# A change to a kernel

A Trainium2 kernel in Tile for eight cores. Each change is traced through the code before it is run; then its result is given, and at the end why.

## The inputs

From the reference program:

~~~python
D_MODEL = 2048
BATCH = 1
SEQ = 512
DEPTH = 1
CHUNK = 64
QBLOCK = 128
FOX_HEADS = 16
FOX_HEAD_DIM = 64
FOX_WIDTH = FOX_HEADS * FOX_HEAD_DIM
MLA_HEADS = 8
MLA_NOPE_DIM = 128
MLA_ROPE_DIM = 64
MLA_V_DIM = 128
MLA_Q_LORA = 512
MLA_KV_LORA = 256
MLA_QK_DIM = MLA_NOPE_DIM + MLA_ROPE_DIM
MLA_WIDTH = MLA_HEADS * MLA_V_DIM
ROPE_THETA = 10000.0
D_FF = 4 * D_MODEL
LN_EPS = 1e-5
RMS_EPS = 1e-6
N_ADA = 6
IN_SPLITS = (3 * FOX_WIDTH, FOX_HEADS, MLA_Q_LORA, MLA_KV_LORA, MLA_ROPE_DIM, D_MODEL, D_MODEL)
D_IN = sum(IN_SPLITS)
kernel_name = 'hybrid_fox_mla_sqrelu_block'
_drawn_inputs = setup_float32
def setup_float32(seed: int = 0) -> dict:
    key = jax.random.key(0)
    ks = jax.random.split(key, 24)
    beta = (8.0 * DEPTH) ** -0.25
    f32 = jnp.float32
    def nrm(k, shape, fan_in, mult=1.0):
        return jax.random.normal(k, shape, f32) * (fan_in ** -0.5) * mult
    def gain(k, shape):
        return 1.0 + 0.02 * jax.random.normal(k, shape, f32)
    def bias(k, shape):
        return 0.02 * jax.random.normal(k, shape, f32)
    return {
        'x': jax.random.normal(ks[0], (BATCH, SEQ, D_MODEL), f32),
        'c': jax.random.normal(ks[1], (BATCH, D_MODEL), f32),
        'w_ada': nrm(ks[2], (DEPTH, D_MODEL, N_ADA * D_MODEL), D_MODEL),
        'b_ada': bias(ks[3], (DEPTH, N_ADA * D_MODEL)),
        'w_in': nrm(ks[4], (DEPTH, D_MODEL, D_IN), D_MODEL),
        'b_forget': jax.random.uniform(ks[5], (DEPTH, FOX_HEADS), f32, minval=1.0, maxval=5.0),
        'g_q_norm': gain(ks[6], (DEPTH, MLA_Q_LORA)),
        'w_q_up': nrm(ks[7], (DEPTH, MLA_Q_LORA, MLA_HEADS * MLA_QK_DIM), MLA_Q_LORA),
        'g_kv_norm': gain(ks[8], (DEPTH, MLA_KV_LORA)),
        'w_kv_up': nrm(ks[9], (DEPTH, MLA_KV_LORA, MLA_HEADS * (MLA_NOPE_DIM + MLA_V_DIM)), MLA_KV_LORA),
        'w_branch_fox': nrm(ks[10], (DEPTH, FOX_WIDTH, D_MODEL), FOX_WIDTH),
        'w_branch_mla': nrm(ks[11], (DEPTH, MLA_WIDTH, D_MODEL), MLA_WIDTH),
        'w_out': nrm(ks[12], (DEPTH, D_MODEL, D_MODEL), D_MODEL, beta),
        'ln1_g': gain(ks[13], (DEPTH, D_MODEL)),
        'ln1_b': bias(ks[14], (DEPTH, D_MODEL)),
        'w_mlp_up': nrm(ks[15], (DEPTH, D_MODEL, D_FF), D_MODEL),
        'w_mlp_down': nrm(ks[16], (DEPTH, D_FF, D_MODEL), D_FF, beta),
        'ln2_g': gain(ks[17], (DEPTH, D_MODEL)),
        'ln2_b': bias(ks[18], (DEPTH, D_MODEL)),
    }
def setup_float32(seed=0):
    import zlib
    import numpy as np
    out = dict(_drawn_inputs(seed))
    spreads = {}
    factors = {'g_q_norm': 8.0,
     'w_q_up': 3.512,
     'g_kv_norm': 8.0,
     'ln1_g': 2.758,
     'ln1_b': 2.81,
     'ln2_g': 2.83,
     'ln2_b': 2.843}
    for name, (base, spread) in spreads.items():
        noise = np.random.default_rng([zlib.crc32(name.encode()), seed]).standard_normal(out[name].shape)
        drawn = base * np.exp(spread * noise) if base else spread * noise
        out[name] = __import__('jax').numpy.asarray(drawn.astype(out[name].dtype))
    for name, factor in factors.items():
        out[name] = (out[name] * factor).astype(out[name].dtype)
    return out
def setup_inputs():
    return {k: jnp.asarray(v).astype(jnp.bfloat16) for k, v in setup_float32(0).items()}
~~~

## The kernel

This version passes the check below.

~~~python
import math
import numpy as np
import ml_dtypes
from concourse import bass, mybir
F32 = mybir.dt.float32
BF = mybir.dt.bfloat16
ACT = mybir.ActivationFunctionType
ALU = mybir.AluOpType
AX = mybir.AxisListType
GROUPS = [list(range(8))]
ALL = ("core_a", "core_b", "hbm")
P = 128
D = 2048
S = 512
ALPHA = 2.0 ** 0.25
LN_EPS = 1e-5
RMS_EPS = 1e-6
CW = 106
MLA_SCALE = 192.0 ** -0.5
def input_shard_spec():
    return {
        "x": (None, None, ALL),
        "w_q_up": (None, None, ALL),
        "w_kv_up": (None, None, ALL),
        "w_branch_fox": (None, None, ALL),
        "w_branch_mla": (None, None, ALL),
        "w_out": (None, None, ALL),
        "w_mlp_up": (None, None, ALL),
        "w_mlp_down": (None, ALL, None),
        "ln1_g": (None, ALL),
        "ln1_b": (None, ALL),
        "ln2_g": (None, ALL),
        "ln2_b": (None, ALL),
    }
def _const_tables():
    bf = ml_dtypes.bfloat16
    ident = np.eye(P, dtype=np.float32)
    q = np.arange(P)[:, None]
    k = np.arange(P)[None, :]
    mask_f = np.where(k <= q, 0.0, -1e30)
    mask_m = np.where(k // 64 <= q // 64, 0.0, -1e30)
    g = CW * np.arange(8)[:, None] + np.arange(P)[None, :]
    valid = np.arange(P)[None, :] < CW
    isq = ((g >= 16) & (g < 528) & valid).astype(np.float32)
    iskv = ((g >= 528) & (g < 784) & valid).astype(np.float32)
    mats = [ident, mask_f, mask_m]
    sel = np.zeros((P, P), np.float32)
    rot = np.zeros((P, P), np.float32)
    for i in range(64):
        p = 528 + 256 + i - 7 * CW
        for h in (0, 64):
            sel[p, h + i] = 1.0
            if i >= 32:
                rot[p, h + i - 32] = -1.0
            else:
                rot[p, h + i + 32] = 1.0
    mats += [sel, rot]
    pos = np.arange(S, dtype=np.float32)
    inv = (10000.0 ** (-np.arange(0, 64, 2, dtype=np.float32) / 64)).astype(np.float32)
    ang = inv[:, None] * pos[None, :]
    cos = np.concatenate([np.cos(ang)] * 2, 0)
    sin = np.concatenate([np.sin(ang)] * 2, 0)
    tabs = np.stack([np.concatenate([cos, cos], 0), np.concatenate([sin, sin], 0), np.concatenate([cos, sin], 0)], 1)
    return (
        np.ascontiguousarray(np.stack(mats, 1)).astype(bf),
        np.ascontiguousarray(tabs).astype(bf),
        np.eye(16, dtype=np.float32),
        np.ascontiguousarray(np.stack([isq.T, iskv.T], 2)[:CW]).astype(bf),
        np.ones((8 * CW,), bf),
    )
def kernel(tc, ins, outs):
    nc = tc.nc
    mats_np, tabs_np, eye16_np, own_np, one_np = _const_tables()
    mats_d = nc.inline_tensor(mats_np, name="mats")
    tabs_d = nc.inline_tensor(tabs_np, name="tabs")
    eye_d = nc.inline_tensor(eye16_np, name="eye16")
    own_d = nc.inline_tensor(own_np, name="own")
    one_d = nc.inline_tensor(one_np, name="onevec")
    gcat = nc.dram_tensor("gcat", [8 * CW], BF)
    out = outs[0]
    with tc.sbuf_pool(name="main", bufs=1) as MP, tc.psum_pool(name="ps", bufs=1) as PS:
        def ring(shape, dtype, name):
            return MP.tile(shape, dtype, name=name, tag="w", bufs=20)
        def vring(shape, dtype, name):
            return MP.tile(shape, dtype, name=name, tag="v", bufs=7)
        def gbuf(name):
            return MP.tile([P, 8, 512], BF, name=name, tag="g8", bufs=4)
        def t(shape, dtype, name, bufs=1, tag=None):
            return MP.tile(shape, dtype, name=name, tag=tag or name, bufs=bufs)
        def f2(shape, dtype, name):
            return MP.tile(shape, dtype, name=name, tag="f2", bufs=8)
        def psA(shape, dtype=F32, name="psa"):
            return PS.tile(shape, dtype, name=name, tag="A", bufs=4)
        def psS(shape, dtype=F32, name="pss"):
            return PS.tile(shape, dtype, name=name, tag="S", bufs=2)
        def psT(shape, dtype=BF, name="pst"):
            return PS.tile(shape, dtype, name=name, tag="T", bufs=2)
        def exchange(dst, src, stream=None, **kw):
            with tc.collective(replica_groups=GROUPS, shared_outs=[dst], sems=1, stream=stream) as cc:
                (recv,) = cc.sems
                inc = cc.remote_dma_broadcast_einops(dst, src, remote_sem=recv, **kw)
                cc.wait_inc(recv, inc, acquire=[dst])
        mm = nc.tensor.matmul
        V = nc.vector
        A = nc.scalar
        GP = nc.gpsimd
        EN = mybir.EngineType
        A.preload_act_table_set("natural_log_exp_and_others")
        pid = nc.sync.partition_id()
        paced = []
        def wload(dst, src, eng=None):
            d = (eng or nc.sync).dma_start(out=dst, in_=src)
            depth = 4 if len(paced) < 5 else 3 if len(paced) < 12 else 2
            if len(paced) >= depth:
                tc.add_manual_dep(d.ins, paced[-depth].ins.name,
                                  mybir.DependencyInfo(mybir.DependencyClass.Sync, mybir.DependencyReason.DATA), reason="paced load")
            paced.append(d)
            return d
        def load_ada(v):
            tiles = []
            src = ins["w_ada"][0, :, bass.ds(pid * 256 + v * D, 256)].rearrange("(p k) c -> p k c", k=16)
            for h in range(2):
                a = ring([P, 8, 256], BF, f"ada{v}_{h}")
                wload(a[:], src[:, 8 * h:8 * h + 8, :])
                tiles.append(a)
            return tiles
        held = {}
        def load_win(col, width, name):
            wt = ring([P, 16, width], BF, name)
            held[name] = wload(wt[:], ins["w_in"][0, :, bass.ds(col, width)].rearrange("(k p) c -> p k c", p=P))
            return wt
        ada = {}
        ms_region = tc.manual_schedule(engines={EN.SP, EN.PE, EN.DVE, EN.Activation})
        ms_region.__enter__()
        mats = t([P, 5, P], BF, "mats_sb")
        A.dma_start(out=mats[:, 0:1, :], in_=mats_d[:, 0:1, :])
        ident = mats[:, 0, :]
        xo = t([P, 4, 256], BF, "xo")
        A.dma_start(out=xo[:], in_=ins["x"][0].rearrange("(b p) d -> p b d", p=P))
        cT = t([P, 16], BF, "cT")
        A.dma_start(out=cT[:], in_=ins["c"][0, :].rearrange("(p k) -> p k", p=P))
        rows = t([8, 256], BF, "rows")
        GP.dma_start(out=gcat[0:16], in_=one_d[0:16])
        GP.dma_start(out=gcat[784:848], in_=one_d[784:848])
        GP.dma_start(out=gcat[16:528], in_=ins["g_q_norm"][0, :])
        GP.dma_start(out=gcat[528:784], in_=ins["g_kv_norm"][0, :])
        ada[1] = load_ada(1)
        nc.sync.dma_start(out=rows[0:6, :], in_=ins["b_ada"][0].rearrange("(v d) -> v d", v=6)[:, bass.ds(pid * 256, 256)])
        nc.sync.dma_start(out=rows[6:7, :], in_=ins["ln1_g"][:, :])
        nc.sync.dma_start(out=rows[7:8, :], in_=ins["ln1_b"][:, :])
        wc = load_win(pid * CW + 3072, CW, "wc")
        ada[0] = load_ada(0)
        held["ada0"] = paced[-2]
        bfor = t([16, 1], BF, "bfor")
        nc.sync.dma_start(out=bfor[:], in_=ins["b_forget"][0, :].unsqueeze(1))
        own = t([CW, 1, 2], BF, "own")
        nc.sync.dma_start(out=own[:], in_=own_d[:, bass.ds(pid, 1), :])
        gown = t([CW, 1], BF, "gown")
        nc.sync.dma_start(out=gown[:], in_=gcat[bass.ds(pid * CW, CW)].unsqueeze(1))
        onehot = t([P, 2], F32, "onehot")
        nc.sync.dma_start(out=onehot[64:80, :], in_=eye_d[:, bass.ds(pid * 2, 2)])
        nc.sync.dma_start(out=onehot[96:112, :], in_=eye_d[:, bass.ds(pid * 2, 2)])
        wk = load_win(pid * P + 1024, P, "wk")
        wq = load_win(pid * P, P, "wq")
        wv = load_win(pid * P + 2048, P, "wv")
        nc.sync.dma_start(out=mats[:, 1:5, :], in_=mats_d[:, 1:5, :])
        ones_bf = t([P, P], BF, "ones_bf")
        V.memset(ones_bf[:], 1.0)
        epsc = t([P, 2], F32, "epsc")
        V.memset(epsc[:, 0:1], LN_EPS)
        V.memset(epsc[:, 1:2], LN_EPS / ALPHA ** 2)
        ones_row = f2([16, S], F32, "ones_row")
        V.memset(ones_row[:], 1.0)
        qa = [t([112, S], BF, f"qa{h}") for h in range(2)]
        ka = [t([112, S], BF, f"ka{h}") for h in range(2)]
        for h in range(2):
            GP.memset(qa[h][64:96, :], 0.0)
            GP.memset(ka[h][64:96, :], 0.0)
        wqu = t([P, 5, 256], BF, "wqu")
        wkv = t([P, 4, 256], BF, "wkv")
        GP.memset(wqu[:, 0, :], 0.0)
        GP.memset(wkv[:, 0, :], 0.0)
        GP.memset(wkv[:, 3, :], 0.0)
        th = t([P, 16], F32, "th")
        A.activation(th[:], cT[:], ACT.Exp, scale=-1.0)
        sc = t([P, 16], F32, "sc")
        V.tensor_scalar(out=sc[:], in0=th[:], scalar1=1e30, scalar2=1.0, op0=ALU.min, op1=ALU.add)
        V.reciprocal(sc[:], sc[:])
        V.tensor_tensor(out=sc[:], in0=sc[:], in1=cT[:], op=ALU.mult)
        scb = t([P, 16, 2], BF, "scb")
        V.tensor_copy(scb[:, :, 0], sc[:])
        V.tensor_tensor(out=scb[:, :, 1], in0=sc[:], in1=scb[:, :, 0], op=ALU.subtract)
        xt = t([P, 2, S], BF, "xt")
        xps = []
        for j in range(2):
            xp = psT([P, S], BF, "xp")
            for b in range(4):
                nc.tensor.transpose(out=xp[:, b * P:(b + 1) * P], in_=xo[:, b, j * P:(j + 1) * P], identity=ident)
            xps.append(xp)
        def mod_cols(vs, name):
            ps = psS([P, len(vs), 2, 2], F32, name + "p")
            for i, v in enumerate(vs):
                for j in range(2):
                    for k in range(16):
                        mm(ps[:, i, j, :], ada[v][k // 8][:, k % 8, j * P:(j + 1) * P], scb[:, k, :], start=k == 0, stop=k == 15)
            sums = t([P, len(vs), 2], F32, name)
            V.tensor_reduce(out=sums[:], in_=ps[:], axis=AX.X, op=ALU.add)
            return sums
        vps = psS([P, 2, 8], BF, "vps")
        for j in range(2):
            nc.tensor.transpose(out=vps[:, j, :], in_=rows[:, j * P:(j + 1) * P], identity=mats[0:8, 0, 0:8])
        vec = t([P, 2, 8], F32, "vec")
        V.tensor_copy(vec[:], vps[:])
        xT = []
        def send_x(j):
            V.tensor_copy(xt[:, j, :], xps[j][:])
            xg = gbuf(f"xT{j}")
            exchange(xg[:], xt[:, j, :], stream=f"h{j}", repeat="R p f -> S p R f")
            xT.append(xg)
        def send_mod(v, name):
            mps = mod_cols((v,), f"mod{v}")
            ms = t([P, 2], F32, f"ms{v}")
            last = V.scalar_tensor_tensor(out=ms[:], in0=mps[:, 0, :], scalar=float(v), in1=vec[:, :, v], op0=ALU.add, op1=ALU.add)
            g = t([P, 8, 2], F32, f"mg{v}")
            exchange(g[:], ms[:], stream="st", repeat="R p f -> S p R f")
            return g, last
        send_x(0)
        mgs, last = send_mod(1, "scale")
        tc.add_manual_dep(held["ada0"].ins, last.ins.name,
                          mybir.DependencyInfo(mybir.DependencyClass.Sync, mybir.DependencyReason.DATA), reason="exchanges first")
        send_x(1)
        gof = t([CW, 1], F32, "gof")
        V.tensor_copy(gof[:], gown[:])
        whi = ring([P, 16, CW], BF, "whi")
        wlo = ring([P, 16, CW], BF, "wlo")
        pc = psA([P, S], name="pc")
        pk = psA([P, S], name="pk")
        pq = psA([P, S], name="pq")
        DTS = [2 * r + j for j in range(2) for r in range(8)]
        def split_w(j, q):
            ds4 = slice(8 * q + j, 8 * q + 8, 2)
            wf = f2([P, 4, CW], F32, "wf")
            V.tensor_tensor(out=wf[:], in0=wc[:, ds4, :], in1=mgs[:, 4 * q:4 * q + 4, j:j + 1].broadcast_to([P, 4, CW]), op=ALU.mult)
            A.copy(whi[:, ds4, :], wf[:])
            V.tensor_tensor(out=wlo[:, ds4, :], in0=wf[:], in1=whi[:, ds4, :], op=ALU.subtract)
        def c_part(j, rs=range(8)):
            for r in rs:
                dt = 2 * r + j
                mm(pc[0:CW, :], whi[:, dt, :], xT[j][:, r, :], start=dt == 0, stop=False)
                mm(pc[0:CW, :], wlo[:, dt, :], xT[j][:, r, :], start=False, stop=dt == 15)
        uT = [vring([P, 4, S], BF, f"uT{j}") for j in range(4)]
        def U(dt):
            return uT[2 * (dt % 2) + dt // 8][:, dt // 2 % 4, :]
        def make_u(j, q):
            for r in range(4 * q, 4 * q + 4):
                dt = 2 * r + j
                s1 = mgs[:, r, j:j + 1]
                s2 = mgh[:, r, j:j + 1]
                if r % 4 < 2:
                    V.tensor_scalar(out=U(dt), in0=xT[j][:, r, :], scalar1=s1, scalar2=s2, op0=ALU.mult, op1=ALU.add)
                else:
                    A.activation(U(dt), xT[j][:, r, :], ACT.Identity, bias=s2, scale=s1)
        def kq_part(w, p, j):
            for r in range(8):
                dt = 2 * r + j
                mm(p[:], w[:, dt, :], U(dt), start=dt == 0, stop=dt == 15)
        wks = [f2([P, 8, P], BF, f"wks{j}") for j in range(2)]
        def scale_wk(j):
            for q in range(2):
                V.tensor_tensor(out=wks[j][:, 4 * q:4 * q + 4, :], in0=wk[:, 8 * q + j:8 * q + 8:2, :],
                                in1=mgs[:, 4 * q:4 * q + 4, j:j + 1].broadcast_to([P, 4, P]), op=ALU.mult)
        def k_part(j):
            for r in range(8):
                mm(pk[:], wks[j][:, r, :], xT[j][:, r, :], start=j + r == 0, stop=j * r == 7)
        def shift_bias(w, n, name):
            bp = psS([P, 2], F32, name + "p")
            for dt in range(16):
                mm(bp[0:n, :], w[:, dt, :], shl[:, dt // 2, dt % 2, :], start=dt == 0, stop=dt == 15)
            b = t([n, 1], F32, name)
            V.tensor_reduce(out=b[:], in_=bp[0:n, :], axis=AX.X, op=ALU.add)
            return b
        split_w(0, 0)
        split_w(0, 1)
        split_w(1, 0)
        split_w(1, 1)
        c_part(0)
        c_part(1, range(0, 4))
        mgh, _ = send_mod(0, "shift")
        c_part(1, range(4, 8))
        scale_wk(0)
        scale_wk(1)
        shl = t([P, 8, 2, 2], BF, "shl")
        V.tensor_copy(shl[:, :, :, 0], mgh[:])
        V.tensor_tensor(out=shl[:, :, :, 1], in0=mgh[:], in1=shl[:, :, :, 0], op=ALU.subtract)
        make_u(0, 0)
        k_part(0)
        cb = shift_bias(wc, CW, "cb")
        cv = f2([CW, S], F32, "cv")
        V.tensor_scalar(out=cv[:], in0=pc[0:CW, :], scalar1=cb[:], scalar2=gof[:], op0=ALU.add, op1=ALU.mult)
        chi = t([CW, S], BF, "cs")
        A.copy(chi[:], cv[:])
        clo = t([CW, S], BF, "rkv")
        V.tensor_tensor(out=clo[:], in0=cv[:], in1=chi[:], op=ALU.subtract)
        csq = f2([CW, S], BF, "csq")
        A.activation(csq[:], pc[0:CW, :], ACT.Square, bias=cb[:])
        cgh = gbuf("cgh")
        cgl = gbuf("cgl")
        exchange(cgh[0:CW], chi[:], stream="h0", repeat="R p f -> S p R f")
        make_u(0, 1)
        rsp = psS([P, 4, 2], F32, "rsp")
        for b in range(4):
            mm(rsp[:, b, :], csq[:, b * P:(b + 1) * P], own[:, 0, :], start=True, stop=True)
        rss = t([P, 8], F32, "rss")
        V.tensor_copy(rss[:], rsp[:].rearrange("p a b -> p (a b)"))
        rsg = t([P, 8, 8], F32, "rsg")
        exchange(rsg[:], rss[:], stream="st", repeat="R p f -> S p R f")
        exchange(cgl[0:CW], clo[:], stream="h1", repeat="R p f -> S p R f")
        k_part(1)
        kb = shift_bias(wk, P, "kb")
        make_u(1, 0)
        make_u(1, 1)
        kq_part(wq, pq, 0)
        kq_part(wq, pq, 1)
        for h in range(2):
            for base in (64, 96):
                GP.tensor_copy(qa[h][base:base + 16, :], onehot[base:base + 16, h:h + 1].broadcast_to([16, S]))
        nc.sync.dma_start(out=wqu[16:CW, 0, 0:192], in_=ins["w_q_up"][0, 0:90, :])
        nc.sync.dma_start(out=wqu[0:CW, 1:4, 0:192], in_=ins["w_q_up"][0, 90:408, :].rearrange("(r p) c -> p r c", p=CW))
        nc.sync.dma_start(out=wqu[0:104, 4, 0:192], in_=ins["w_q_up"][0, 408:512, :])
        nc.sync.dma_start(out=wkv[104:CW, 0, :], in_=ins["w_kv_up"][0, 0:2, :])
        nc.sync.dma_start(out=wkv[0:CW, 1:3, :], in_=ins["w_kv_up"][0, 2:214, :].rearrange("(r p) c -> p r c", p=CW))
        nc.sync.dma_start(out=wkv[0:42, 3, :], in_=ins["w_kv_up"][0, 214:256, :])
        tabs = t([P, 3, S], BF, "tabs_sb")
        nc.sync.dma_start(out=tabs[:], in_=tabs_d[:])
        wg = []
        for s in range(2):
            src = ins["w_in"][0, :, bass.ds(pid * 256 + 3920 + s * D, 256)].rearrange("(k p) c -> p k c", p=P)
            for h in range(2):
                w = ring([P, 8, 256], BF, f"wg{s}_{h}")
                wload(w[:], src[:, 8 * h:8 * h + 8, :])
                wg.append(w)
        bc4 = t([P, 5, 256], BF, "bc4")
        for i, nme in enumerate(("ln1_g", "ln1_b", "ln2_g", "ln2_b")):
            nc.sync.dma_start(out=bc4[:, i, :], in_=ins[nme][0, :].partition_broadcast(P))
        nc.sync.dma_start(out=bc4[:, 4, :], in_=ins["b_ada"][0, bass.ds(pid * 256 + 5 * D, 256)].partition_broadcast(P))
        wbr = []
        for nme in ("w_branch_fox", "w_branch_mla"):
            w = ring([P, 8, 256], BF, nme)
            wload(w[:], ins[nme][0].rearrange("(k p) c -> p k c", p=P))
            wbr.append(w)
        wo = []
        for h in range(2):
            w = ring([P, 8, 256], BF, f"wo{h}")
            wload(w[:], ins["w_out"][0, h * 1024:(h + 1) * 1024, :].rearrange("(k p) c -> p k c", p=P))
            wo.append(w)
        for v in (2, 4, 3, 5):
            ada[v] = load_ada(v)
        w1 = []
        for h in range(8):
            w = ring([P, 2, 1024], BF, f"w1_{h}")
            wload(w[:], ins["w_mlp_up"][0, h * 256:(h + 1) * 256, :].rearrange("(k p) c -> p k c", p=P))
            w1.append(w)
        w2 = []
        for h in range(8):
            w = ring([P, D], BF, f"w2_{h}")
            held[f"w2_{h}"] = wload(w[:], ins["w_mlp_down"][0, h * P:(h + 1) * P, :])
            w2.append(w)
        tg = [vring([P, 4, 256], F32, f"tg{h}") for h in range(2)]
        gps = {}
        def gates_mm(half, s, j, part=None):
            hs = slice(half * 256, half * 256 + 256)
            if j == 0 and not part:
                gps[half, s] = psA([P, 2, 256], name="gp")
            gp = gps[half, s]
            for dt in range(16) if part is None else range(8 * part, 8 * part + 8):
                mm(gp[:, j, :], wg[2 * s + dt // 8][:, dt % 8, j * P:(j + 1) * P], U(dt)[:, hs],
                   start=dt == 0, stop=dt == 15)
        def gates_act(half, s):
            ge = f2([P, 2, 256], F32, "ge")
            A.activation(ge[:], gps[half, s][:], ACT.Exp, scale=-1.0)
            V.tensor_scalar(out=ge[:], in0=ge[:], scalar1=1e18, scalar2=None, op0=ALU.min)
            A.activation(ge[:], ge[:], ACT.Ln, bias=1.0)
            A.activation(tg[half][:, 2 * s:2 * s + 2, :], ge[:], ACT.Exp, scale=-1.0)
        def gates(half, s):
            gates_mm(half, s, 0)
            gates_mm(half, s, 1)
            gates_act(half, s)
        nbf = t([16, 1], F32, "nbf")
        V.tensor_scalar(out=nbf[:], in0=bfor[:], scalar1=-1.0, scalar2=None, op0=ALU.mult)
        fy = f2([16, S], F32, "fy")
        V.tensor_scalar(out=fy[:], in0=cgh[0:16, 0, :], scalar1=-1.0, scalar2=nbf[:], op0=ALU.mult, op1=ALU.add)
        fa = f2([16, S], F32, "fa")
        A.activation(fa[:], fy[:], ACT.Abs)
        A.activation(fa[:], fa[:], ACT.Exp, scale=-1.0)
        A.activation(fa[:], fa[:], ACT.Ln, bias=1.0)
        for h in range(2):
            V.tensor_scalar(out=ka[h][0:64, :], in0=pk[64 * h:64 * h + 64, :], scalar1=kb[64 * h:64 * h + 64, :], scalar2=None, op0=ALU.add)
        for h in range(2):
            A.activation(qa[h][0:64, :], pq[64 * h:64 * h + 64, :], ACT.Copy, scale=0.125)
        pv = psA([P, 4, P], name="pv")
        for b in range(4):
            for dt in range(16):
                mm(pv[:, b, :], U(dt)[:, b * P:(b + 1) * P], wv[:, dt, :], start=dt == 0, stop=dt == 15)
        rtot = t([P, 4, 2], F32, "rtot")
        V.tensor_reduce(out=rtot[:].rearrange("p a b -> p (a b)"), in_=rsg[:].rearrange("p r f -> p f r"), axis=AX.X, op=ALU.add)
        V.tensor_scalar(out=rtot[:, :, 0], in0=rtot[:, :, 0], scalar1=1.0 / (512 * MLA_SCALE ** 2),
                        scalar2=RMS_EPS / MLA_SCALE ** 2, op0=ALU.mult, op1=ALU.add)
        V.tensor_scalar(out=rtot[:, :, 1], in0=rtot[:, :, 1], scalar1=1.0 / 256, scalar2=RMS_EPS, op0=ALU.mult, op1=ALU.add)
        rroot = t([P, 4, 2], F32, "rroot")
        A.activation(rroot[:], rtot[:], ACT.Ln)
        A.activation(rroot[:], rroot[:], ACT.Exp, scale=-0.5)
        rhi = t([P, 4, 2], BF, "rhi")
        V.tensor_copy(rhi[:], rroot[:])
        rlo = t([P, 4, 2], F32, "rlo")
        V.tensor_tensor(out=rlo[:], in0=rroot[:], in1=rhi[:], op=ALU.subtract)
        for n, r0, r1 in ((CW, 0, 4), (104, 4, 5)):
            A.activation(wqu[0:n, r0:r1, 192:224], wqu[0:n, r0:r1, 160:192], ACT.Copy, scale=-1.0)
            A.copy(wqu[0:n, r0:r1, 224:256], wqu[0:n, r0:r1, 128:160])
        V.scalar_tensor_tensor(out=fa[:], in0=fy[:], scalar=0.0, in1=fa[:], op0=ALU.max, op1=ALU.add)
        fc = f2([16, S], F32, "fc")
        V.tensor_tensor_scan(out=fc[:], data0=ones_row[:], data1=fa[:], initial=0.0, op0=ALU.mult, op1=ALU.add)
        gates_mm(0, 0, 0)
        gates_mm(0, 0, 1)
        rbc = {}
        for i in (1, 0):
            rp = psA([P, S], name="rp")
            for e, root in enumerate((rroot, rlo)):
                dgr = f2([P, 4, P], BF, "dgr")
                for b in range(4):
                    V.tensor_scalar(out=dgr[:, b, :], in0=ident, scalar1=root[:, b, i:i + 1], scalar2=None, op0=ALU.mult)
                mm(rp[:], ones_bf[:], dgr[:].rearrange("p a b -> p (a b)"), start=e == 0, stop=e == 1)
            rb = f2([P, S], F32, "rb")
            A.copy(rb[:], rp[:])
            rbc[i] = rb
        rq, rkv = rbc[0], rbc[1]
        vf = t([P, 4, P], BF, "vf")
        V.tensor_copy(vf[:], pv[:])
        fh = t([16, S], BF, "fh")
        V.tensor_copy(fh[:], fc[:])
        for h in range(2):
            V.tensor_copy(ka[h][64:80, :], fh[:])
        fl = t([16, S], BF, "fl")
        V.tensor_tensor(out=fl[:], in0=fc[:], in1=fh[:], op=ALU.subtract)
        for h in range(2):
            V.tensor_copy(ka[h][96:112, :], fl[:])
        tabq = f2([P, S], F32, "tabq")
        V.tensor_tensor(out=tabq[:], in0=rq[:], in1=tabs[:, 2, :], op=ALU.mult)
        gates_act(0, 0)
        def hilo(ps, scale_bc, name):
            full = f2([P, S], F32, name + "f")
            V.tensor_tensor(out=full[:], in0=ps[:], in1=scale_bc[:], op=ALU.mult)
            hi = t([P, S], BF, name)
            A.copy(hi[:], full[:])
            lo = t([P, S], BF, name + "l")
            V.tensor_tensor(out=lo[:], in0=full[:], in1=hi[:], op=ALU.subtract)
            return hi, lo
        pkn = psA([P, S], name="pkn")
        for i, src in enumerate((cgh, cgl)):
            for r in range(4):
                mm(pkn[:], wkv[0:CW, r, 0:P], src[0:CW, 4 + r, :], start=i + r == 0, stop=i * r == 3)
        kn, knl = hilo(pkn, rkv, "kn")
        pqn = psA([P, S], name="pqn")
        for i, src in enumerate((cgh, cgl)):
            for r in range(5):
                n = 104 if r == 4 else CW
                mm(pqn[:], wqu[0:n, r, 0:P], src[0:n, r, :], start=i + r == 0, stop=i * r == 4)
        qn, qnl = hilo(pqn, rq, "qn")
        ybuf = [t([P, 2, 256], BF, f"y{h}") for h in range(2)]
        kr = t([P, S], BF, "kr")
        qr = t([P, S], BF, "qr")
        vm = t([P, 4, P], BF, "vm")
        def fill_kr():
            pra = psA([P, S], name="pra")
            mm(pra[:], mats[0:CW, 3, :], cgh[0:CW, 7, :], start=True, stop=True)
            prb = psA([P, S], name="prb")
            mm(prb[:], mats[0:CW, 4, :], cgh[0:CW, 7, :], start=True, stop=True)
            kr1 = f2([P, S], F32, "kr1")
            kr2 = f2([P, S], F32, "kr2")
            V.tensor_tensor(out=kr1[:], in0=pra[:], in1=tabs[:, 0, :], op=ALU.mult)
            V.tensor_tensor(out=kr2[:], in0=prb[:], in1=tabs[:, 1, :], op=ALU.mult)
            V.tensor_tensor(out=kr[:], in0=kr1[:], in1=kr2[:], op=ALU.add)
        def fill_qr():
            pqr = psA([P, S], name="pqr")
            for r in range(5):
                n = 104 if r == 4 else CW
                mm(pqr[:], wqu[0:n, r, P:256], cgh[0:n, r, :], start=r == 0, stop=r == 4)
            V.tensor_tensor(out=qr[:], in0=pqr[:], in1=tabq[:], op=ALU.mult)
        def fill_vm():
            pvm = psA([P, 4, P], name="pvm")
            for b in range(4):
                for r in range(4):
                    mm(pvm[:, b, :], cgh[0:CW, 4 + r, b * P:(b + 1) * P], wkv[0:CW, r, P:256], start=r == 0, stop=r == 3)
            for b in range(4):
                A.activation(vm[:, b, :], pvm[:, b, :], ACT.Copy, scale=rroot[:, b, 1:2])
        g1h, s2p, gpr, bpr = [t([P, 2], F32, n) for n in ("g1h", "s2p", "gpr", "bpr")]
        def fill_gate1():
            mp2 = mod_cols((2,), "mod1")
            V.tensor_tensor(out=g1h[:], in0=mp2[:, 0, :], in1=vec[:, :, 2], op=ALU.add)
            V.tensor_scalar(out=g1h[:], in0=g1h[:], scalar1=1.0 / ALPHA, scalar2=None, op0=ALU.mult)
        def fill_mod2():
            mp2 = mod_cols((4, 3), "mod2")
            V.scalar_tensor_tensor(out=s2p[:], in0=mp2[:, 0, :], scalar=1.0, in1=vec[:, :, 4], op0=ALU.add, op1=ALU.add)
            V.tensor_tensor(out=gpr[:], in0=vec[:, :, 6], in1=s2p[:], op=ALU.mult)
            V.tensor_tensor(out=bpr[:], in0=vec[:, :, 7], in1=s2p[:], op=ALU.mult)
            V.tensor_tensor(out=bpr[:], in0=bpr[:], in1=vec[:, :, 3], op=ALU.add)
            V.tensor_tensor(out=bpr[:], in0=bpr[:], in1=mp2[:, 1, :], op=ALU.add)
        def att_s(kind, qi):
            w = (qi + 1) * P
            qs = slice(qi * P, qi * P + P)
            sp = psS([P, S], F32, "sp")
            if kind < 2:
                mm(sp[:, 0:w], qa[kind][:, qs], ka[kind][:, 0:w], start=True, stop=False)
                mm(sp[:, w - P:w], ident, mats[:, 1, :], start=False, stop=True)
            else:
                mm(sp[:, 0:w], qn[:, qs], kn[:, 0:w], start=True, stop=False)
                mm(sp[:, 0:w], qn[:, qs], knl[:, 0:w], start=False, stop=False)
                mm(sp[:, 0:w], qnl[:, qs], kn[:, 0:w], start=False, stop=False)
                mm(sp[:, 0:w], qr[:, qs], kr[:, 0:w], start=False, stop=False)
                mm(sp[:, w - P:w], ident, mats[:, 2, :], start=False, stop=True)
            nm = t([P, 1], F32, "nm", bufs=4)
            V.tensor_reduce(out=nm[:], in_=sp[:, 0:w], axis=AX.X, op=ALU.max, negate=True)
            pe = t([P, S], BF, "pe", bufs=4)
            sm = t([P, 1], F32, "sm", bufs=4)
            A.activation(pe[:, 0:w], sp[:, 0:w], ACT.Exp, bias=nm[:], accum_out=sm[:])
            return pe, sm
        def att_n(kind, qi, pe, sm):
            w = (qi + 1) * P
            rs = t([P, 1], F32, "rs", bufs=4)
            V.reciprocal(rs[:], sm[:])
            V.tensor_scalar(out=pe[:, 0:w], in0=pe[:, 0:w], scalar1=rs[:], scalar2=None, op0=ALU.mult)
        def att_t(kind, qi, pe, sm):
            pt = psT([P, 4, P], BF, "pt")
            for kb in range(qi + 1):
                nc.tensor.transpose(out=pt[:, kb, :], in_=pe[:, kb * P:(kb + 1) * P], identity=ident)
            pT = t([P, 4, P], BF, "pT", bufs=4)
            if kind == 2:
                A.copy(pT[:, 0:qi + 1, :], pt[:, 0:qi + 1, :])
            else:
                V.tensor_copy(pT[:, 0:qi + 1, :], pt[:, 0:qi + 1, :])
            return pT
        def att_v(kind, qi, half, pT):
            yp = psA([P, P], name="yp")
            vv = vf if kind < 2 else vm
            for kb in range(qi + 1):
                mm(yp[:], vv[:, kb, :], pT[:, kb, :], start=kb == 0, stop=kb == qi)
            o = slice((qi % 2) * P, (qi % 2) * P + P)
            if kind < 2:
                r = slice(64 * kind, 64 * kind + 64)
                V.tensor_copy(ybuf[half][r, 0, o], yp[r, :])
            else:
                A.copy(ybuf[half][:, 1, o], yp[:])
        mgb = []
        mts = {}
        bps = {}
        yg = []
        def branch_mm(half, s, j):
            if j == 0:
                bps[half, s] = psA([P, 2, 256], name="bp")
            for r in range(8):
                mm(bps[half, s][:, j, :], wbr[s][:, r, j * P:(j + 1) * P], yg[half][:, r, s * 256:s * 256 + 256], start=r == 0, stop=r == 7)
        def branch(half, s, done=False):
            if not done:
                branch_mm(half, s, 0)
                branch_mm(half, s, 1)
            bp = bps[half, s]
            mt = t([P, 2, 256], BF, f"mt{s}", tag="pT", bufs=4)
            V.tensor_tensor(out=mt[:], in0=bp[:], in1=tg[half][:, 2 * s:2 * s + 2, :], op=ALU.mult)
            mts[half, s] = mt
            if s == 1:
                ml = t([P, 2, 256], BF, "ml", tag=f"y{half}")
                V.tensor_tensor(out=ml[:], in0=mts[half, 0][:], in1=mt[:], op=ALU.add)
                g = gbuf(f"mgb{half}")
                mgb.append(g)
                exchange(g[:].rearrange("p r (t f) -> p r t f", t=2), ml[:], stream=f"h{half}", repeat="R p t f -> S p R t f")
        def send_y(half):
            g = gbuf(f"yg{half}")
            yg.append(g)
            exchange(g[:].rearrange("p r (t f) -> p r t f", t=2), ybuf[half][:], stream=f"h{half}",
                     repeat="R p t f -> S p R t f")
        units = [(k, 2 * h + q, h) for h in range(2) for ks in ((0, 1), (2,)) for q in range(2) for k in ks]
        fill_kr()
        fill_qr()
        fill = {0: [lambda: gates_mm(0, 1, 0)], 1: [lambda: (gates_mm(0, 1, 1), gates_act(0, 1))], 2: [fill_vm],
                4: [lambda: gates_mm(1, 0, 0, 0)], 5: [lambda: gates_mm(1, 0, 0, 1)], 6: [fill_gate1],
                8: [lambda: gates_mm(1, 0, 1, 0)], 9: [lambda: (gates_mm(1, 0, 1, 1), gates_act(1, 0))],
                12: [lambda: branch_mm(0, 0, 0)], 13: [lambda: branch_mm(0, 0, 1)]}
        stS, stT = {}, {}
        n = len(units)
        for i in range(n + 3):
            if i < n:
                stS[i] = att_s(*units[i][:2])
            if 1 <= i <= n:
                att_n(*units[i - 1][:2], *stS[i - 1])
            for f in fill.get(i, []):
                f()
            if 2 <= i <= n + 1:
                stT[i - 2] = att_t(*units[i - 2][:2], *stS[i - 2])
            if i >= 3:
                att_v(*units[i - 3], stT[i - 3])
                if i - 3 == n // 2 - 1:
                    send_y(0)
                if i - 3 == n - 1:
                    send_y(1)
        zz = []
        ug = []
        rstd1 = []
        zqs = []
        sg1 = []
        schls = []
        ops = {}
        def wout(half, j):
            if j == 0:
                zz.append(t([P, 2, 256], BF, f"z{half}", tag=f"ka{half}"))
                zqs.append(t([P, 2, 256], BF, "zq", tag=("knl", "qnl")[half]))
            z, zq = zz[half], zqs[half]
            op = psA([P, 256], name="op")
            for k in range(16):
                mm(op[:], wo[k // 8][:, k % 8, j * P:(j + 1) * P], mgb[half][:, k // 2, (k % 2) * 256:(k % 2) * 256 + 256],
                   start=k == 0, stop=k == 15)
            V.scalar_tensor_tensor(out=z[:, j, :], in0=op[:], scalar=g1h[:, j:j + 1], in1=xt[:, j, half * 256:half * 256 + 256],
                                   op0=ALU.mult, op1=ALU.add)
            V.tensor_tensor(out=zq[:, j, :], in0=z[:, j, :], in1=z[:, j, :], op=ALU.mult)
        def ln1_stats(half):
            z, zq = zz[half], zqs[half]
            sp = psS([P, 4], F32, "stp")
            for i, src in enumerate((z, zq)):
                for b in range(2):
                    for j in range(2):
                        mm(sp[:, 2 * i + b:2 * i + b + 1], src[:, j, b * P:(b + 1) * P], ones_bf[:, 0:1], start=j == 0, stop=j == 1)
            st = t([P, 4], F32, "st", bufs=2)
            V.tensor_copy(st[:], sp[:])
            sg = t([P, 8, 4], F32, "sg", bufs=2)
            exchange(sg[:], st[:], stream="st", repeat="R p f -> S p R f")
            sg1.append(sg)
        def ln1_scale(half):
            sg = sg1[half]
            tot = t([P, 4], F32, "tot", bufs=2)
            V.tensor_reduce(out=tot[:], in_=sg[:].rearrange("p r f -> p f r"), axis=AX.X, op=ALU.add)
            m2 = t([P, 2], F32, "m2", bufs=2)
            V.tensor_tensor(out=m2[:], in0=tot[:, 0:2], in1=tot[:, 0:2], op=ALU.mult)
            V.scalar_tensor_tensor(out=m2[:], in0=m2[:], scalar=-1.0 / D, in1=tot[:, 2:4], op0=ALU.mult, op1=ALU.add)
            sc4 = t([P, 4], F32, f"sc4{half}")
            A.activation(m2[:], m2[:], ACT.Ln, bias=epsc[:, 1:2], scale=1.0 / D)
            A.activation(sc4[:, 0:2], m2[:], ACT.Exp, scale=-0.5)
            V.scalar_tensor_tensor(out=sc4[:, 2:4], in0=tot[:, 0:2], scalar=-1.0 / D, in1=sc4[:, 0:2], op0=ALU.mult, op1=ALU.mult)
            rstd1.append(sc4)
            shi = t([P, 4], BF, "shi", bufs=2)
            V.tensor_copy(shi[:], sc4[:])
            slo = t([P, 4], F32, f"slo{half}")
            V.tensor_tensor(out=slo[:], in0=sc4[:], in1=shi[:], op=ALU.subtract)
            dgs = []
            for src in (sc4, slo):
                dg = f2([P, 4, P], BF, "dg")
                for i in range(4):
                    V.tensor_scalar(out=dg[:, i, :], in0=ident, scalar1=src[:, i:i + 1], scalar2=None, op0=ALU.mult)
                dgs.append(dg)
            schls.append(dgs)
        def ln1_bc(half):
            z, schl = zz[half], schls[half]
            bp = psS([P, 4, P], F32, "bcp")
            for e, dg in enumerate(schl):
                mm(bp[:].rearrange("p a b -> p (a b)"), ones_bf[:], dg[:].rearrange("p a b -> p (a b)"), start=e == 0, stop=e == 1)
            t1 = f2([P, 2, 256], F32, "t1")
            rb = bp[:, 0:2, :].rearrange("p a b -> p (a b)").unsqueeze(1).broadcast_to([P, 2, 256])
            nb = bp[:, 2:4, :].rearrange("p a b -> p (a b)").unsqueeze(1).broadcast_to([P, 2, 256])
            V.tensor_tensor(out=t1[:], in0=z[:], in1=rb, op=ALU.mult)
            V.tensor_tensor(out=t1[:], in0=t1[:], in1=nb, op=ALU.add)
            u2 = t([P, 2, 256], BF, "u2", tag=f"qa{half}")
            for j in range(2):
                last = A.activation(u2[:, j, :], t1[:, j, :], ACT.Identity, bias=bpr[:, j:j + 1], scale=gpr[:, j:j + 1])
            if half == 0:
                tc.add_manual_dep(held["w2_0"].ins, last.ins.name,
                                  mybir.DependencyInfo(mybir.DependencyClass.Sync, mybir.DependencyReason.DATA), reason="exchanges first")
            g = gbuf(f"ug{half}")
            ug.append(g)
            exchange(g[:].rearrange("p r (t f) -> p r t f", t=2), u2[:], stream=f"h{half}", repeat="R p t f -> S p R t f")
        hT = [vring([P, 8, 256], BF, f"hT{h}") for h in range(2)]
        def up(half, hts):
            for ht in hts:
                hp = psA([P, 256], name="hp")
                for k in range(16):
                    mm(hp[:], w1[k // 2][:, k % 2, ht * P:(ht + 1) * P], ug[half][:, k // 2, (k % 2) * 256:(k % 2) * 256 + 256],
                       start=k == 0, stop=k == 15)
                rl = t([P, 256], BF, "rl", bufs=3)
                A.activation(rl[:], hp[:], ACT.Relu)
                V.tensor_tensor(out=hT[half][:, ht, :], in0=rl[:], in1=rl[:], op=ALU.mult)
        g2 = t([P, 256], F32, "g2")
        def gate2():
            g2p = psS([P, 256], F32, "g2p")
            for k in range(16):
                mm(g2p[:], scb[:, k, 0:1].broadcast_to([P, P]), ada[5][k // 8][:, k % 8, :], start=k == 0, stop=k == 15)
            V.tensor_tensor(out=g2[:], in0=g2p[:], in1=bc4[:, 4, :], op=ALU.add)
        x1 = []
        def residual(half):
            for b in (2 * half, 2 * half + 1):
                x = t([P, 256], F32, "x1", tag="pe", bufs=4)
                zt = psT([P, 2, P], BF, "zt")
                for j in range(2):
                    nc.tensor.transpose(out=zt[:, j, :], in_=zz[half][:, j, (b % 2) * P:(b % 2) * P + P], identity=ident)
                s4 = rstd1[half]
                V.tensor_scalar(out=x[:], in0=zt[:].rearrange("p a b -> p (a b)"), scalar1=s4[:, b % 2:b % 2 + 1],
                                scalar2=s4[:, 2 + b % 2:3 + b % 2], op0=ALU.mult, op1=ALU.add)
                V.scalar_tensor_tensor(out=x[:], in0=x[:], scalar=ALPHA, in1=bc4[:, 0, :], op0=ALU.mult, op1=ALU.mult)
                V.scalar_tensor_tensor(out=x[:], in0=bc4[:, 1, :], scalar=ALPHA, in1=x[:], op0=ALU.mult, op1=ALU.add)
                x1.append(x)
        parts, rvs, rr, sts, sgs, outs_d, sqs = {}, {}, {}, {}, {}, {}, {}
        def down_mm(b, pieces, half_cols, ch):
            half = b // 2
            ts = slice((b % 2) * P, (b % 2) * P + P)
            w = 256 // pieces
            per = 512 // w
            key = (b, half_cols)
            if ch == 0:
                parts[key] = (vring if pieces == 1 else f2)([P, 8, w], BF, f"part{b}_{half_cols}")
            dp = psA([P, per, w], name="dp")
            for ht in range(8):
                rhs = w2[ht][:].rearrange("p (r c) -> p r c", r=8)[:, per * ch:per * ch + per, half_cols * w:half_cols * w + w]
                mm(dp[:], hT[half][:, ht, ts], rhs, start=ht == 0, stop=ht == 7)
            dst = parts[key][:, per * ch:per * ch + per, :]
            last = ch == 8 // per - 1
            if not last:
                A.copy(dst, dp[:])
            else:
                h = per // 2
                A.copy(dst[:, 0:h], dp[:, 0:h])
                V.tensor_copy(dst[:, h:per], dp[:, h:per])
                rvs[key] = (ring if pieces == 1 else f2)([P, 8, w], BF, f"rv{b}_{half_cols}")
                exchange(rvs[key][:], parts[key][:], stream=f"d{b % 2}", rearrange="R p S f -> S p R f")
        def ln2_sum(b, pieces, i):
            w = 256 // pieces
            cs = slice(i * w, i * w + w)
            if i == 0:
                sts[b] = t([P, 2, pieces], F32, f"st2_{pieces}", bufs=2)
                rr[b] = t([P, 256], F32, "r", tag=("cs", "rkv")[b % 2])
            rv, st, r = rvs[b, i], sts[b], rr[b]
            if b == 3:
                ap = psS([P, w], F32, "ap")
                for k in range(8):
                    mm(ap[:], ident, rv[:, k, :], start=k == 0, stop=k == 7)
            else:
                for h in (4, 2):
                    V.tensor_tensor(out=rv[:, 0:h, :], in0=rv[:, 0:h, :], in1=rv[:, h:2 * h, :], op=ALU.add)
                ap = t([P, w], F32, "ap", tag="pT", bufs=4)
                V.tensor_tensor(out=ap[:], in0=rv[:, 0, :], in1=rv[:, 1, :], op=ALU.add)
            a3 = t([P, 256], F32, "a3", tag=("vf", "vm")[b % 2])
            V.tensor_tensor(out=a3[:, cs], in0=ap[:], in1=g2[:, cs], op=ALU.mult)
            V.scalar_tensor_tensor(out=r[:, cs], in0=a3[:, cs], scalar=1.0, in1=x1[b][:, cs], op0=ALU.mult, op1=ALU.add,
                                   accum_out=st[:, 0, i:i + 1])
            rq2 = t([P, 256], F32, "rq2", tag="pT", bufs=4)
            sqs[b] = A.activation(rq2[:, cs], r[:, cs], ACT.Square, accum_out=st[:, 1, i:i + 1])
        def ln2_send(b, pieces):
            sg = t([P, 8, 2, pieces], F32, f"sg2_{pieces}", bufs=2)
            exchange(sg[:], sts[b][:], stream="st", repeat="R p f i -> S p R f i")
            sgs[b] = sg
        def ln2_out(b, pieces):
            r, sg = rr[b], sgs[b]
            tot = t([P, 2], F32, "tot2", bufs=2)
            V.tensor_reduce(out=tot[:], in_=sg[:].rearrange("p r f i -> p f r i"), axis=AX.XY, op=ALU.add)
            m2 = t([P, 1], F32, "m22", bufs=2)
            V.tensor_tensor(out=m2[:], in0=tot[:, 0:1], in1=tot[:, 0:1], op=ALU.mult)
            V.scalar_tensor_tensor(out=m2[:], in0=m2[:], scalar=-1.0 / D, in1=tot[:, 1:2], op0=ALU.mult, op1=ALU.add)
            rs = t([P, 1], F32, "rs2", bufs=2)
            A.activation(m2[:], m2[:], ACT.Ln, bias=epsc[:, 0:1], scale=1.0 / D)
            A.activation(rs[:], m2[:], ACT.Exp, scale=-0.5)
            V.tensor_scalar(out=tot[:, 0:1], in0=tot[:, 0:1], scalar1=1.0 / D, scalar2=None, op0=ALU.mult)
            V.scalar_tensor_tensor(out=r[:], in0=r[:], scalar=tot[:, 0:1], in1=bc4[:, 2, :], op0=ALU.subtract, op1=ALU.mult)
            ob = t([P, 256], BF, "ob", bufs=2)
            V.scalar_tensor_tensor(out=ob[:], in0=r[:], scalar=rs[:], in1=bc4[:, 3, :], op0=ALU.mult, op1=ALU.add)
            og = ring([P, 8, 256], BF, f"og{b}")
            exchange(og[:], ob[:], stream=f"h{b % 2}", repeat="R p f -> S p R f")
            outs_d[b] = nc.sync.dma_start(out=out[0, b * P:(b + 1) * P, :], in_=og[:].rearrange("p r f -> p (r f)"))
        branch(0, 0, True)
        branch(0, 1)
        gates(1, 1)
        branch(1, 0)
        wout(0, 0)
        wout(0, 1)
        branch_mm(1, 1, 0)
        ln1_stats(0)
        branch_mm(1, 1, 1)
        branch(1, 1, True)
        gate2()
        ln1_scale(0)
        fill_mod2()
        ln1_bc(0)
        wout(1, 0)
        wout(1, 1)
        up(0, (0,))
        ln1_stats(1)
        up(0, (1,))
        ln1_scale(1)
        up(0, (2, 3))
        ln1_bc(1)
        up(0, (4, 5, 6, 7))
        residual(0)
        up(1, (0, 1, 2, 3))
        residual(1)
        up(1, (4, 5, 6, 7))
        for b in range(4):
            down_mm(b, 1, 0, 0)
            down_mm(b, 1, 0, 1)
            if b:
                ln2_sum(b - 1, 1, 0)
                ln2_send(b - 1, 1)
            down_mm(b, 1, 0, 2)
            down_mm(b, 1, 0, 3)
            if b:
                ln2_out(b - 1, 1)
        ln2_sum(3, 1, 0)
        ln2_send(3, 1)
        ln2_out(3, 1)
        tc.add_manual_dep(outs_d[2].ins, sqs[3].ins.name,
                          mybir.DependencyInfo(mybir.DependencyClass.Sync, mybir.DependencyReason.DATA), reason="moments first")
        ms_region.__exit__(None, None, None)
~~~

## The check

Each version is built for the chip and then run in the instruction-level simulator with its race detector on. The run must end, and the outputs must be finite and agree with the reference within bounds. A version can fail by a data race, a semaphore race, a deadlock, NaN or inf, wrong values, a read of memory that it has not written, or a refusal by the build. The simulator fills memory that was never written with NaN and refuses most reads of bytes that still belong to an earlier tile. Tile gives a tile its slot at its first write; tiles of one tag take their slots in the order in which the code first writes them, while other ready work may be reordered; a deadlock over slots is found when the kernel is built.

## Change 1, to the kernel above

~~~diff
--- before.py
+++ after.py
@@ -149,8 +149,6 @@
         nc.sync.dma_start(out=rows[6:7, :], in_=ins["ln1_g"][:, :])
         nc.sync.dma_start(out=rows[7:8, :], in_=ins["ln1_b"][:, :])
         wc = load_win(pid * CW + 3072, CW, "wc")
-        ada[0] = load_ada(0)
-        held["ada0"] = paced[-2]
         bfor = t([16, 1], BF, "bfor")
         nc.sync.dma_start(out=bfor[:], in_=ins["b_forget"][0, :].unsqueeze(1))
         own = t([CW, 1, 2], BF, "own")
@@ -160,6 +158,8 @@
         onehot = t([P, 2], F32, "onehot")
         nc.sync.dma_start(out=onehot[64:80, :], in_=eye_d[:, bass.ds(pid * 2, 2)])
         nc.sync.dma_start(out=onehot[96:112, :], in_=eye_d[:, bass.ds(pid * 2, 2)])
+        ada[0] = load_ada(0)
+        held["ada0"] = paced[-2]
         wk = load_win(pid * P + 1024, P, "wk")
         wq = load_win(pid * P, P, "wq")
         wv = load_win(pid * P + 2048, P, "wv")
@@ -206,11 +206,6 @@
             sums = t([P, len(vs), 2], F32, name)
             V.tensor_reduce(out=sums[:], in_=ps[:], axis=AX.X, op=ALU.add)
             return sums
-        vps = psS([P, 2, 8], BF, "vps")
-        for j in range(2):
-            nc.tensor.transpose(out=vps[:, j, :], in_=rows[:, j * P:(j + 1) * P], identity=mats[0:8, 0, 0:8])
-        vec = t([P, 2, 8], F32, "vec")
-        V.tensor_copy(vec[:], vps[:])
         xT = []
         def send_x(j):
             V.tensor_copy(xt[:, j, :], xps[j][:])
@@ -225,24 +220,21 @@
             exchange(g[:], ms[:], stream="st", repeat="R p f -> S p R f")
             return g, last
         send_x(0)
+        vps = psS([P, 2, 8], BF, "vps")
+        for j in range(2):
+            nc.tensor.transpose(out=vps[:, j, :], in_=rows[:, j * P:(j + 1) * P], identity=mats[0:8, 0, 0:8])
+        vec = t([P, 2, 8], F32, "vec")
+        V.tensor_copy(vec[:], vps[:])
         mgs, last = send_mod(1, "scale")
         tc.add_manual_dep(held["ada0"].ins, last.ins.name,
                           mybir.DependencyInfo(mybir.DependencyClass.Sync, mybir.DependencyReason.DATA), reason="exchanges first")
         send_x(1)
-        gof = t([CW, 1], F32, "gof")
-        V.tensor_copy(gof[:], gown[:])
         whi = ring([P, 16, CW], BF, "whi")
         wlo = ring([P, 16, CW], BF, "wlo")
         pc = psA([P, S], name="pc")
         pk = psA([P, S], name="pk")
         pq = psA([P, S], name="pq")
         DTS = [2 * r + j for j in range(2) for r in range(8)]
-        def split_w(j, q):
-            ds4 = slice(8 * q + j, 8 * q + 8, 2)
-            wf = f2([P, 4, CW], F32, "wf")
-            V.tensor_tensor(out=wf[:], in0=wc[:, ds4, :], in1=mgs[:, 4 * q:4 * q + 4, j:j + 1].broadcast_to([P, 4, CW]), op=ALU.mult)
-            A.copy(whi[:, ds4, :], wf[:])
-            V.tensor_tensor(out=wlo[:, ds4, :], in0=wf[:], in1=whi[:, ds4, :], op=ALU.subtract)
         def c_part(j, rs=range(8)):
             for r in rs:
                 dt = 2 * r + j
@@ -269,8 +261,8 @@
             for q in range(2):
                 V.tensor_tensor(out=wks[j][:, 4 * q:4 * q + 4, :], in0=wk[:, 8 * q + j:8 * q + 8:2, :],
                                 in1=mgs[:, 4 * q:4 * q + 4, j:j + 1].broadcast_to([P, 4, P]), op=ALU.mult)
-        def k_part(j):
-            for r in range(8):
+        def k_part(j, rs=range(8)):
+            for r in rs:
                 mm(pk[:], wks[j][:, r, :], xT[j][:, r, :], start=j + r == 0, stop=j * r == 7)
         def shift_bias(w, n, name):
             bp = psS([P, 2], F32, name + "p")
@@ -279,22 +271,36 @@
             b = t([n, 1], F32, name)
             V.tensor_reduce(out=b[:], in_=bp[0:n, :], axis=AX.X, op=ALU.add)
             return b
-        split_w(0, 0)
-        split_w(0, 1)
-        split_w(1, 0)
-        split_w(1, 1)
+        wfs = []
+        for j in range(2):
+            for q in range(2):
+                ds4 = slice(8 * q + j, 8 * q + 8, 2)
+                wf = f2([P, 4, CW], F32, "wf")
+                V.tensor_tensor(out=wf[:], in0=wc[:, ds4, :], in1=mgs[:, 4 * q:4 * q + 4, j:j + 1].broadcast_to([P, 4, CW]), op=ALU.mult)
+                A.copy(whi[:, ds4, :], wf[:])
+                wfs.append((ds4, wf))
+                if len(wfs) > 1:
+                    ds4, wf = wfs[-2]
+                    V.tensor_tensor(out=wlo[:, ds4, :], in0=wf[:], in1=whi[:, ds4, :], op=ALU.subtract)
+        ds4, wf = wfs[-1]
+        V.tensor_tensor(out=wlo[:, ds4, :], in0=wf[:], in1=whi[:, ds4, :], op=ALU.subtract)
+        gof = t([CW, 1], F32, "gof")
+        V.tensor_copy(gof[:], gown[:])
         c_part(0)
         c_part(1, range(0, 4))
-        mgh, _ = send_mod(0, "shift")
+        mgh, last = send_mod(0, "shift")
+        tc.add_manual_dep(held["wq"].ins, last.ins.name,
+                          mybir.DependencyInfo(mybir.DependencyClass.Sync, mybir.DependencyReason.DATA), reason="exchanges first")
         c_part(1, range(4, 8))
         scale_wk(0)
-        scale_wk(1)
         shl = t([P, 8, 2, 2], BF, "shl")
         V.tensor_copy(shl[:, :, :, 0], mgh[:])
         V.tensor_tensor(out=shl[:, :, :, 1], in0=mgh[:], in1=shl[:, :, :, 0], op=ALU.subtract)
+        k_part(0, range(0, 4))
+        cb = shift_bias(wc, CW, "cb")
+        k_part(0, range(4, 8))
+        scale_wk(1)
         make_u(0, 0)
-        k_part(0)
-        cb = shift_bias(wc, CW, "cb")
         cv = f2([CW, S], F32, "cv")
         V.tensor_scalar(out=cv[:], in0=pc[0:CW, :], scalar1=cb[:], scalar2=gof[:], op0=ALU.add, op1=ALU.mult)
         chi = t([CW, S], BF, "cs")
~~~

### Trace

1. The hunks, in order.
   - `ada[0] = load_ada(0)` and `held["ada0"]` move on the SP queue below bfor, own, gown and onehot; tag "w".
   - The `vps`/`vec` block (tag "S", rows) moves below `send_x(0)`.
   - `gof` moves down, and the function `split_w` goes.
   - `k_part` gains `rs`.
   - The split of `wc` is inlined, with the `wlo` subtraction one step behind (tag "f2", `whi`/`wlo` in tag "w").
   - `send_mod(0)` now returns `last`, and `held["wq"]` gets a Sync dependency on it.
   - `scale_wk(1)`, `k_part(0)` and `shift_bias(wc…)` are reordered (pk bank, tag "S").

2. The moved ada0 load. The loads passing through `wload` keep their order: ada1_0, ada1_1, wc, ada0_0, ada0_1, wk, wq, wv. So `paced[-2]` is still ada0_0, and the pacing partners are unchanged: ada0_1 on entry 0, wk on entry 2 (wc), wq on entry 3 (ada0_0). The small loads now precede ada0's wait on mod1. `gown` reads `gcat`, written by four GP DMAs; those depend on nothing that SP issues. The move lets `gown` go earlier, but ada0's former wait was on DVE and never ordered the GP writes, so no protection is lost.

3. `vps` and tag "S". First writes before: vps, mod1p, mod0p, cbp, rsp. After: vps still comes before mod1p because `send_x(0)` writes no "S" tile. With two slots, mod0p needs vps released by `V.tensor_copy(vec[:], vps[:])`, which precedes mod1's last instruction on DVE. `rows` is loaded before wc on SP. `vec` is written before `in1=vec[:, :, v]`. This is sound.

4. The inlined split, run by hand. Trip 1: ds4 = 0,2,4,6; one entry, no subtraction. Trip 2: ds4 = 8..14, whi copied, then `wfs[-2]` is trip 1 and wlo[0,2,4,6] is written. Trip 3 (j=1, q=0): whi 1,3,5,7; wlo 8..14. Trip 4: whi 9..15; wlo 1,3,5,7. After the loop: wlo 9..15. All 16 rows of both are written before `c_part`. Reusing the names `ds4` and `wf` does no harm, since each trip reassigns them first.

5. Tag "f2", eight slots. Order: ones_row, four wf, wks0, wks1, cv, then csq. That is the old order, because `scale_wk(1)` still precedes cv. At most ones_row and four wf live together there; csq is the ninth and a wf slot is free by then.

6. The pk group. Starts at j+r = 0; r 0..3, then the cb matmuls, then r 4..7, later j=1 with stop at r=7. cb's `bp` is a tag "S" tile and pk a tag "A" tile, so cb's `start` clears bits in another bank; the Trainium skill's PSUM page confines that clearing to the one bank. DVE: `scale_wk(0)`, shl, cb's reduce, `scale_wk(1)`. The reduce waits for PE's r 0..3, needing only wks[0]. No loop arises there.

7. `gof` is written before `cv` reads it. It now precedes mod0's reduce on DVE and needs gown, which SP issues ahead of ada0. Closed.

8. The new dependency: `held["wq"]` waits for mod0's `V.scalar_tensor_tensor(out=ms[:] …)`. The name exists, since `load_win` stores `held[name]`. SP keeps code order within `tc.manual_schedule(engines={EN.SP, EN.PE, EN.DVE, EN.Activation})`, so wq and everything after it on SP (wv, mats[1:5], wqu …) stands behind it. Question: does anything mod0 needs come from behind that wait?
   - Its data: ada0 (before wq on SP), scb, and vec. All free of wq.
   - Exchanges: are they issued on SP after wq? The passing `held["w2_0"]` waits on `u2`, which needs send_y and later exchanges written after w2_0. An SP-issued exchange would have hung there, so exchanges do not stand behind SP's queue.
   - Its engine order: mod0's matmuls follow `c_part(0)` and `c_part(1, range(0, 4))` on PE, and mod0's last DVE instruction follows the wlo subtractions. Both therefore need `whi` and `wlo` written.

9. Does the writing of `whi` depend on wq? By data, no. By slot, `whi = ring([P, 16, CW], BF, "whi")` is in tag "w", as are wq and wv. First writes in that tag, by code: ada1_0, ada1_1, wc, ada0_0, ada0_1, wk, wq (7th), wv (8th), whi (9th), wlo (10th). There are 20 slots, so space is not the obstacle. The order is: tiles of one tag are first written in code order, so whi's first write comes after wq's and wv's.

10. The chain follows from this. wq's DMA waits for mod0's last DVE instruction. That waits for mod0's matmuls, behind `c_part(0)` on PE, which reads `whi[:, dt, :]`. whi's first write, `A.copy(whi[:, ds4, :], wf[:])`, must come after wq's and wv's first writes, the DMAs that are waiting. That is a cycle.

11. Do the existing holds form the same cycle? `held["ada0"]` waits for mod1's last instruction. Between ada0 and that instruction the needed tiles, scb, xt, mod1p, vps, vec and ms among them, are not in tag "w". `held["w2_0"]` waits for u2; the tag "w" tiles after w2_0 are w2_1.., rv and og, and u2 needs none of them. So both are free of the loop; the new hold is the first to have a needed "w" tile (whi, wlo) ranked behind the held one. Before the change wq waited only for pacing on ada0_0, whose own wait ends at mod1.

12. Weighing. Arithmetic, PSUM groups, tags "S" and "f2", and the moved reads all close. What remains is the loop wq → mod0's last → c_part → whi → wq's place in tag "w". It does not depend on timing, and a build that allots slots in tag order should find it. The one doubt is whether the tag order binds while free slots remain; the stated ordering of first writes makes no exception. The forecast is a deadlock, found when the kernel is built.

Verdict before the run: it deadlocks (chance of passing: 22 in 100).

### Result

The version deadlocked.

~~~text
concourse.bass_interp.DeadlockException: Deadlock detected!
Core 0, ins I-141, InstDMACopy from kernel.py::112 deadlocked waiting for instruction I-336, InstTensorScalarPtr from kernel.py::218 to complete in instruction I-141
Core 0, ins I-143, InstDMACopy from kernel.py::112 deadlocked waiting for instruction I-141, InstDMACopy from kernel.py::112 to start in instruction I-143
Core 0, ins I-144, InstDMACopy from kernel.py::166 deadlocked waiting for instruction I-143, InstDMACopy from kernel.py::112 to start in instruction I-144
Core 0, ins I-260, InstTensorCopy from kernel.py::280 deadlocked waiting for instruction I-143, InstDMACopy from kernel.py::112 to start in instruction I-260
Core 0, ins I-263, InstTensorCopy from kernel.py::280 deadlocked waiting for instruction I-260, InstTensorCopy from kernel.py::280 to start in instruction I-263
Core 0, ins I-263, InstTensorCopy from kernel.py::280 deadlocked waiting for instruction I-143, InstDMACopy from kernel.py::112 to start in instruction I-263
Core 0, ins I-264, InstTensorTensor from kernel.py::284 deadlocked waiting for instruction I-260, InstTensorCopy from kernel.py::280 to complete in instruction I-264
Core 0, ins I-266, InstTensorTensor from kernel.py::279 deadlocked waiting for instruction I-264, InstTensorTensor from kernel.py::284 to start in instruction I-266
Core 0, ins I-267, InstTensorCopy from kernel.py::280 deadlocked waiting for instruction I-266, InstTensorTensor from kernel.py::279 to complete in instruction I-267
Core 0, ins I-267, InstTensorCopy from kernel.py::280 deadlocked waiting for instruction I-143, Inst
~~~

## Trying a fix

Steps 9 and 10 found this fault. I-141 is the held `wq` load, I-336 the `ms` instruction of mod0, I-143 the `wv` load, and I-260 the first `whi` copy; I-144 is the `mats[:, 1:5, :]` load. The message is cut after I-267.

~~~diff
--- before.py
+++ after.py
@@ -162,7 +162,4 @@
         held["ada0"] = paced[-2]
         wk = load_win(pid * P + 1024, P, "wk")
-        wq = load_win(pid * P, P, "wq")
-        wv = load_win(pid * P + 2048, P, "wv")
-        nc.sync.dma_start(out=mats[:, 1:5, :], in_=mats_d[:, 1:5, :])
         ones_bf = t([P, P], BF, "ones_bf")
         V.memset(ones_bf[:], 1.0)
@@ -287,4 +284,7 @@
         gof = t([CW, 1], F32, "gof")
         V.tensor_copy(gof[:], gown[:])
+        wq = load_win(pid * P, P, "wq")
+        wv = load_win(pid * P + 2048, P, "wv")
+        nc.sync.dma_start(out=mats[:, 1:5, :], in_=mats_d[:, 1:5, :])
         c_part(0)
         c_part(1, range(0, 4))
~~~

`whi` and `wlo` now take ranks 7 and 8 of tag "w", `wq` and `wv` ranks 9 and 10, so mod0 needs nothing behind the hold. The SP order, the pacing partners and the total of 20 slots stay. All readers of `wq`, `wv` and `mats[:, 1:5, :]` come later in the code. The remaining risk is another fault of the change that the deadlock hid, such as one in the reordered PE work; steps 3 to 7 found none. Chance of passing: 88 in 100.

The patched version passed the check.

The run confirms that writing `whi` and `wlo` ahead of `wq` and `wv` in tag "w" ends the deadlock, and that no second fault of the change shows in this check; the patched version was not run on a chip. The patch cures the fault. The hold on `wq` already waited for work behind both writes, so no wait is added, and nothing of the change is given up.

## Why change 1 failed

The rule that decides the case is printed with the check: tiles of one tag are first written in the order in which the code writes them. It binds even with slots free: ten first writes, up to `wlo`, meet 20 slots. Before the change `whi` also stood behind `wv`, but `wq` was only paced on ada0_0, which is held by mod1, and mod1 needs no tile behind it in the tag.

On a chip. The build stops while the instructions are being ordered, so no program exists and nothing reaches a chip.

The trace in hindsight. The forecast of a deadlock was right, and steps 9 and 10 decided it.

Step 12's doubt, "whether the tag order binds while free slots remain", is settled by the first `whi` copy waiting for the `wv` load to start with at least ten of 20 slots unused. The patched version keeps the hold, the tag and its 20 slots, changes the order of the first writes, and passes.

Step 8's claim that exchanges do not sit on SP's queue is an inference from `held["w2_0"]`, since the issuing engine is not printed; the verdict does not need it.

To carry over. When a change makes the first write of a tile, such as a load, wait for a later instruction, list the tiles of its tag that are first written after it. Do the same for the tag of each first write that stands behind it on a queue kept in code order. If the awaited instruction needs one of them, by data or by engine order, the build deadlocks even with free slots.
